# A change to a kernel

A Trainium2 kernel in raw Bass. Each change is traced through the code before it is run; then its result is given, and at the end why.

## The inputs

From the reference program:

~~~python
D_MODEL = 1024
BATCH = 1
SEQ = 512
DEPTH = 2
N_EVEN = (DEPTH + 1) // 2
N_ODD = DEPTH // 2
EPS = 1e-6
D_FF = 2816
N_MEM = 256
XA_HEADS = 4
XA_HEAD_DIM = D_MODEL // XA_HEADS
A_HEADS = 8
A_HEAD_DIM = 64
A_WIDTH = A_HEADS * A_HEAD_DIM
KV_RANK = 256
IDX_HEADS = 8
IDX_DIM = 64
TOPK_MAX = 256
Q_BLOCK = 128
B_WIDTH = D_MODEL - A_WIDTH
B_BLOCKS = 8
B_BLOCK_DIM = B_WIDTH // B_BLOCKS
CONV_W = 4
LRU_C = 8.0
EVEN_SPLITS = (A_WIDTH, KV_RANK, IDX_HEADS * IDX_DIM, IDX_DIM, IDX_HEADS, B_WIDTH, B_WIDTH)
EVEN_IN = sum(EVEN_SPLITS)
GLA_HEADS = 4
GLA_DK = D_MODEL // 2
GLA_DV = D_MODEL
GLA_DKH = GLA_DK // GLA_HEADS
GLA_DVH = GLA_DV // GLA_HEADS
GLA_GATE_RANK = 16
GLA_TAU = 16.0
GLA_CHUNK = 64
ODD_SPLITS = (GLA_DK, GLA_DK, GLA_DV, GLA_GATE_RANK, GLA_DV)
ODD_IN = sum(ODD_SPLITS)
N_FFN1_PRE, N_FFN1_POST, N_MIX_PRE, N_MIX_POST, N_XA_PRE, N_XA_POST, N_MEM_NORM, N_FFN2_PRE, N_FFN2_POST = range(9)
N_NORMS = 9
~~~

The reference program's inputs, by name, type and shape:

~~~text
x: float32 [1, 512, 1024]
mem: float32 [1, 256, 1024]
norms: float32 [2, 9, 1024]
ffn_w_gu: float32 [2, 2, 1024, 5632]
ffn_w_down: float32 [2, 2, 2816, 1024]
xa_w_q: float32 [2, 1024, 1024]
xa_w_kv: float32 [2, 1024, 2048]
xa_w_o: float32 [2, 1024, 1024]
ev_w_in: float32 [1, 1024, 2376]
ev_kv_norm: float32 [1, 256]
ev_w_uk: float32 [1, 256, 512]
ev_w_uv: float32 [1, 256, 512]
ev_conv_w: float32 [1, 4, 512]
ev_conv_b: float32 [1, 512]
ev_w_ra: float32 [1, 8, 64, 64]
ev_b_ra: float32 [1, 8, 64]
ev_w_ri: float32 [1, 8, 64, 64]
ev_b_ri: float32 [1, 8, 64]
ev_lam: float32 [1, 512]
ev_w_out: float32 [1, 1024, 1024]
od_w_in: float32 [1, 1024, 3088]
od_w_g2: float32 [1, 16, 512]
od_b_g: float32 [1, 512]
od_head_norm: float32 [1, 256]
od_w_out: float32 [1, 1024, 1024]
~~~

## The kernel

This version passes the check below. Parts that the changes do not touch are left out, as marked.

~~~python
import numpy as np
import concourse.bass as bass
from concourse import mybir
from contextlib import ExitStack
DM, SEQ, NMEM = 1024, 512, 256
DFF = 2816
P = 128
KT = DM // P
TT = SEQ // P
FT = DFF // P
MT = NMEM // P
EPS = 1e-6
UB = 8
# ... lines 14 to 16 left out
IH, ID = 8, 64
TOPK = min(256, SEQ // 4)
RANK = 256
LRUT = 512 // P
CONV = 4
GH, GDK, GDV = 4, 128, 256
# ... lines 23 to 26 left out
AHEAD = 4
# ... lines 28 to 42 left out
def unit_starts(parts):
    at, n = {}, 0
# ... lines 45 to 49 left out
def trunk(nc, parts, x, mem, wstream, cols, gains, post_gains, mem_gains, head_gain, w_ra, w_ri, w_g2, out):
    f32, f32r = mybir.dt.float32, mybir.dt.float32r
    ALU, ACT, AX = mybir.AluOpType, mybir.ActivationFunctionType, mybir.AxisListType
    U, _ = unit_starts(parts)
# ... lines 54 to 56 left out
    with ctx:
# ... lines 58 to 65 left out
        eps = sb("eps", [P, 2])
        h = sb("h", [P, TT, DM])
        f = sb("f", [P, TT, DM])
        x_hi = sb("x_hi", [P, KT, SEQ], f32r)
        x_lo = sb("x_lo", [P, KT, SEQ], f32r)
# ... lines 71 to 73 left out
        tmp = sb("tmp", [P, 4, SEQ])
# ... lines 75 to 122 left out
        with ExitStack() as own:
# ... lines 124 to 127 left out
            g_kr = part_sb("g_kr", [P, GH, SEQ])
            g_krt = part_sb("g_krt", [P, TT, GH, P])
            g_v = part_sb("g_v", [P, TT, DM])
            g_r = part_sb("g_r", [P, KT, SEQ])
# ... lines 132 to 134 left out
            g_S = part_sb("g_S", [P, GH, 3, GDV])
# ... lines 136 to 139 left out
            g_st = part_sb("g_st", [P, 4, TT * GH])
            g_keep = part_sb("g_keep", [P, SEQ])
        ps = ctx.enter_context(nc.psum_tensor("ps", [P, 8, SEQ], f32))
        def bank(b):
            return ps[:, b, :]
        w_in = [sem("w_in0"), sem("w_in1")]
        w_hi_ready = sem("w_hi_ready")
        w_ready = sem("w_ready")
        w_free = sem("w_free")
# ... lines 149 to 167 left out
        o_full = sem("o_full")
# ... lines 169 to 171 left out
        p_free = sem("p_free")
        v_ready = sem("v_ready")
# ... lines 174 to 194 left out
        g_names = ["z_full", "z", "abs", "exp", "ln", "G", "e", "qk", "krT", "krt", "att_full", "att", "u_full",
                   "S", "o_full", "osq", "root", "on", "oT", "y", "y_hi", "y_ready", "w2_in", "gain_in",
                   "mask", "keep", "zero"]
        gs = {n: sem("g_" + n) for n in g_names}
# ... lines 199 to 204 left out
        for i, (kind, _, _) in enumerate(parts):
            seg, k = UNITS[kind][-1]
            OUT.append((U[i, seg], k // 2))
        SLOT, LAST_USE, n = [], [], 0
        in_slot = {}
        for i, (kind, _, _) in enumerate(parts):
            for seg, k in UNITS[kind]:
                for q in range(k):
                    u = U[i, seg] + q
                    late = q - (k - late_units(i)) if seg in ("down", "out") else -1
                    if late >= 0:
                        SLOT.append(SLOTS + late)
                        LAST_USE.append(U[i, seg] + k // 2 + 2 * late + 1 if kind == "ffn" else U[i, "v"] + KT - 1)
# ... lines 218 to 227 left out
        def weights(u, at=slice(None)):
            s = SLOT[u]
            if s >= SLOTS:
                return w_late[:, 2 * (s - SLOTS), at], w_late[:, 2 * (s - SLOTS) + 1, at]
            return w_hi[:, s, at], w_lo[:, s, at]
        nffn = [sum(k == "ffn" for k, _, _ in parts[:i]) for i in range(NP)]
        ncross = [sum(k == "cross" for k, _, _ in parts[:i]) for i in range(NP)]
        PROJ = {"ffn": {}, "cross": {"k": KT, "q": KT},
                "even": {"q_idx": 4, "c_kv": 2, "kw_idx": 1, "x_b": 4, "uk": 4, "gate": 4, "q": 4},
                "gla": {"g_lr": 1, "q": 4, "k": 4, "r": KT}}
        PT0, n = {}, 0
        for i, (kind, _, _) in enumerate(parts):
            for seg, k in PROJ[kind].items():
# ... lines 241 to 248 stand in the diff
        ATO = {"ffn": 0, "cross": XH * 2, "even": AH // 2, "gla": 0}
        A0 = [sum(ATI[k] for k, _, _ in parts[:i]) for i in range(NP)]
        O0 = [sum(ATO[k] for k, _, _ in parts[:i]) for i in range(NP)]
        def split_hi(act, v):
            act.wait_ge(w_in[v % 2], (v // 2 + 1) * 16)
            if LAST_USE[v] is not None:
                act.wait_ge(w_free, LAST_USE[v] + 3)
            nc.scalar.activation(weights(v)[0], w_raw[:, v % 2, :], ACT.Copy).then_inc(w_hi_ready, 1)
        def split_lo(dve, v):
            dve.wait_ge(w_hi_ready, v + 1)
            wh, wl = weights(v)
            nc.vector.tensor_tensor(wl, w_raw[:, v % 2, :], wh.bitcast(f32), ALU.subtract).then_inc(w_ready, 1)
        def split_hi_in_loop(act, v, like):
            act.wait_ge(w_in[like % 2], v * 8 + (16 if like % 2 == 0 else 8))
            act.wait_ge(w_free, v - (SLOTS - 3))
            nc.scalar.activation(weights(like)[0], w_raw[:, like % 2, :], ACT.Copy).then_inc(w_hi_ready, 1)
        def split_lo_in_loop(dve, v, like):
            dve.wait_ge(w_hi_ready, v + 1)
            wh, wl = weights(like)
            nc.vector.tensor_tensor(wl, w_raw[:, like % 2, :], wh.bitcast(f32), ALU.subtract).then_inc(w_ready, 1)
        def three(dst, wh, wl, xh, xl, start, stop):
            nc.tensor.matmul(dst, wh, xh, start=start, stop=False)
            nc.tensor.matmul(dst, wh, xl, start=False, stop=False)
            return nc.tensor.matmul(dst, wl, xh, start=False, stop=stop)
        def unit_tile(pe, v, like, dst, xh, xl):
            pe.wait_ge(w_ready, v + 1)
            wh, wl = weights(like)
            for b in range(UB):
                at = slice(b * P, (b + 1) * P)
                last = three(dst, wh[:, at], wl[:, at], xh[:, b, :], xl[:, b, :], b == 0, b == UB - 1)
            last.then_inc(w_free, 1)
# ... lines 280 to 289 left out
        def _(sp):
# ... lines 291 to 294 left out
            with sp.Fori(1, NU // 2) as i:
                for s in range(2):
                    sp.wait_ge(w_ready, 2 * i + (s - 1))
                    sp.dma_start(w_raw[:, s:s + 1, :], wstream[bass.ds(2 * i + s, 1)].rearrange("o p c -> p o c"))\
                        .then_inc(w_in[s], 16)
            if NU % 2:
                sp.wait_ge(w_ready, NU - 2)
# ... lines 302 to 307 left out
        def _(pool):
            nc.gpsimd.memset(ident[:, :], 0.0).then_inc(consts, 1)
            nc.gpsimd.memset(ones[:, :], 1.0).then_inc(consts, 1)
            nc.gpsimd.memset(eps[:, 0:1], EPS).then_inc(consts, 1)
            nc.gpsimd.memset(eps[:, 1:2], 4 * EPS).then_inc(consts, 1)
# ... lines 313 to 315 left out
            def even(i):
# ... lines 317 to 331 left out
                for c in range(LRUT):
                    pool.wait_ge(p_free, PT0[i, "x_b"] + c + 3)
# ... lines 334 to 351 left out
            def gla(i):
# ... lines 353 to 371 left out
        def _(act):
# ... lines 373 to 376 left out
            act.sem_inc(p_free, 2)
            def post_square(i, hf, t):
                u0, nu = OUT[i]
                if t < TT - 1:
                    act.wait_ge(o_full, (TT - 1) * (2 * i + hf) + t + 1)
                else:
                    act.wait_ge(w_free, u0 + nu * (hf + 1) + 2)
                if TT * 2 * i + TT * hf + t > 0:
                    act.wait_ge(o_sq, TT * (2 * i + hf) + t)
                at = 24 + 4 * hf + t
                nc.scalar.activation(tmp[:, 0, :], bank(4 * (1 - hf) + t), ACT.Square,
                                     scale=(2.0 if parts[i][0] == "ffn" else 1.0) / 32,
                                     accum_out=stat[:, i + 1, at:at + 1]).then_inc(o_sq, 1)
# ... lines 390 to 392 left out
            def post_mean(i, t):
                if feeds_selection(i):
                    act.wait_ge(full_ssq, TT * (i - 1) + t + 1)
                    bias = eps[:, 1:2]
                else:
                    act.wait_ge(half_ssq, sum(not feeds_selection(k) for k in range(1, i + 1)))
                    act.wait_ge(o_sq, TT * (2 * i - 1) + t + 1)
                    bias = stat[:, i, t:t + 1]
                nc.scalar.activation(stat[:, i, 4 + t:5 + t], stat[:, i, 28 + t:29 + t], ACT.Sqrt,
                                     bias=bias).then_inc(post_root, 1)
            def norm(i):
# ... lines 404 to 406 left out
                def square(t):
# ... lines 408 to 413 left out
                    nc.scalar.activation(tmp[:, 0:2, :].rearrange("p a b -> p (a b)"), h[:, t, :], ACT.Square,
                                         scale=1.0 / 32, accum_out=stat[:, i, 12 + t:13 + t]).then_inc(h_sq, 1)
                    act.wait_ge(h_sq, TT * i + t + 1)
                    nc.scalar.activation(stat[:, i, 16 + t:17 + t], stat[:, i, 12 + t:13 + t], ACT.Sqrt,
                                         bias=eps[:, 0:1]).then_inc(pre_root, 1)
                def upper(t):
                    for b in range(2):
                        act.wait_ge(xT_ready, 2 * TT * i + 2 * t + b + 1)
                        nc.scalar.activation(x_hi[:, 4 * b:4 * b + 4, t * P:(t + 1) * P],
                                             bank(4 + 2 * (t % 2) + b).rearrange("p (k c) -> p k c", k=4),
                                             ACT.Copy).then_inc(x_hi_ready, 1)
                def key(k):
                    u = U[i, "k"] + k
                    act.wait_ge(w_free, u + 3)
                    nc.scalar.activation(c_kT[:, k, :], bank((PT0[i, "k"] + k) % 2)[:, 0:NMEM], ACT.Copy)\
                        .then_inc(p_free, 1)
# ... lines 430 to 478 left out
            def ffn(i):
                n0, u0 = nffn[i] * FT, U[i, "gate_up"]
                act.preload_act_table(ACT.Silu)
                with act.Fori(0, FT // 2) as it:
                    for jj in range(2):
                        j = 2 * it + jj
                        split_hi_in_loop(act, 2 * j + (u0 + AHEAD), u0 + 2 * jj + AHEAD)
                        act.wait_ge(w_free, 2 * j + (u0 + 4))
                        act.wait_ge(act_ready, j + (n0 + 1))
                        nc.scalar.activation(tmp[:, jj, :], bank(2 * jj), ACT.Silu).then_inc(silu_ready, 1)
# ... lines 489 to 502 left out
            def mem_norm(i):
# ... lines 504 to 509 left out
                nc.scalar.activation(c_stat[:, 4:4 + MT], c_stat[:, 0:MT], ACT.Sqrt, scale=1.0 / DM,
                                     bias=eps[:, 0:1]).then_inc(mem_root, 1)
# ... lines 512 to 539 left out
            def project(i, seg, n, dst, w=SEQ, func=ACT.Copy, at=0, first=0):
                u0, t0 = U[i, seg], PT0[i, seg]
                for j in range(first, n):
                    act.wait_ge(w_free, j + (u0 + 3))
                    nc.scalar.activation(dst[:, j, at:at + w], proj_bank(i, t0 + j)[:, 0:w], func).then_inc(p_free, 1)
                    split_hi(act, j + (u0 + AHEAD))
# ... lines 546 to 548 left out
            def attend(i, heads, p, st, scale, slots, out_banks, nk, direct, beside=None):
                a0, o0 = A0[i], O0[i]
                N = heads * TT
                for step in range(N + 1):
                    if step < N:
                        act.wait_ge(at_sm, a0 + step + 1)
# ... lines 555 to 557 left out
                        nc.scalar.activation(dst, bank(step % 2)[:, 0:w] if direct else dst,
                                             ACT.Exp, bias=st[:, c + 1:c + 2], scale=scale,
                                             accum_out=st[:, c + 2:c + 3]).then_inc(at_e, 1)
# ... lines 561 to 571 left out
            def upper_out(i, g, o, slots):
                k, b, idx = slots(g, o)
                act.wait_ge(at_o, O0[i] + idx + 1)
                nc.scalar.activation(x_hi[:, k, :], bank(b), ACT.Copy).then_inc(at_ohi, 1)
            def cross(i, upper):
                for hf in range(2):
# ... lines 578 to 582 left out
                    act.wait_ge(w_free, U[i, "v"] + 4 * hf + 6)
                    nc.scalar.activation(c_v[:, :, hf * SEQ:(hf + 1) * SEQ], ps[:, 2 - 2 * hf:4 - 2 * hf, :], ACT.Copy)\
                        .then_inc(v_ready, 1)
# ... lines 586 to 589 left out
            def even(i):
# ... lines 591 to 600 left out
                nc.scalar.activation(e_lam[:, 1, :], e_lam[:, 0, :], ACT.Exp, scale=-1.0).then_inc(e["lam_exp"], 1)
                project(i, "q_idx", 4, e_qi)
                project(i, "c_kv", 2, e_ck)
                act.wait_ge(p_free, PT0[i, "c_kv"] + 4)
                for k in range(2):
                    nc.scalar.activation(tmp[:, k, :], e_ck[:, k, :], ACT.Square).then_inc(e["sq"], 1)
                act.wait_ge(w_free, U[i, "kw_idx"] + 3)
# ... lines 608 to 610 left out
                nc.scalar.activation(e_wi[:, :], bank(b)[ID:ID + IH, :], ACT.Copy).then_inc(p_free, 1)
                split_units(i, "kw_idx", 1)
                def latent(n):
                    if n == 2:
                        act.wait_ge(e["ms"], 1)
                        nc.scalar.activation(e_t[:, 1, :], tmp[:, 2, :], ACT.Sqrt).then_inc(e["rs"], 1)
                    elif n in (12, 15):
                        k = (n - 12) // 3
                        act.wait_ge(e["ckn"], k + 1)
                        nc.scalar.activation(e_ck_hi[:, k, :], e_ck[:, k, :], ACT.Copy).then_inc(e["ck_hi"], 1)
                for n in range((TT - 1) * IH):
# ... lines 622 to 625 left out
                    nc.scalar.activation(tmp[:, n % 2, 0:w], bank(2 + n % 2)[:, 0:w], ACT.Relu).then_inc(e["relu"], 1)
# ... lines 627 to 629 left out
                for n in range(4):
                    if n < 3:
                        act.wait_ge(e["uk_full"], n + 1)
                    else:
                        act.wait_ge(w_free, U[i, "uk"] + 3)
                    nc.scalar.activation(e_kT[:, n, :], bank((PT0[i, "uk"] + n) % 2), ACT.Copy).then_inc(p_free, 1)
                split_units(i, "uk", 2)
                act.wait_ge(w_free, U[i, "uv"] + 3)
                nc.scalar.activation(e_v[:, :, :], ps[:, 4:8, :], ACT.Copy).then_inc(v_ready, 1)
                project(i, "gate", 4, e_gate)
                act.preload_act_table(ACT.Sigmoid)
                for n, (dst, bias) in enumerate(((f_r, COLS["b_ra"]), (f_i, COLS["b_ri"]))):
                    for c in range(LRUT):
                        act.wait_ge(e["gates"], n * LRUT + c + 1)
                        nc.scalar.activation(dst[:, c, :], bank(gate_bank[n * LRUT + c]), ACT.Sigmoid,
                                             bias=col[:, bias + c:bias + c + 1]).then_inc(e["sig"], 1)
# ... lines 646 to 648 left out
                for c in range(LRUT):
                    act.wait_ge(e["sig"], c + 1)
                    nc.scalar.activation(tmp[:, c, :], f_r[:, c, :], ACT.Exp, scale=e_lam[:, 7, c:c + 1])\
                        .then_inc(e["exp"], 1)
                    act.wait_ge(e["exp"], c + 1)
                    nc.scalar.activation(f_r[:, c, :], f_r[:, c, :], ACT.Tanh, scale=e_lam[:, 6, c:c + 1])\
                        .then_inc(e["tanh"], 1)
                project(i, "q", 2, e_qT)
                for c in range(LRUT):
                    nc.scalar.activation(e_gate[:, c, :], e_gate[:, c, :], ACT.Gelu_apprx_tanh).then_inc(e["gelu"], 1)
                project(i, "q", 4, e_qT, first=2)
                act.preload_act_table(ACT.Exp)
                def recurrence_steps(step):
                    if step == 11:
                        act.wait_ge(e["bv"], LRUT)
                        act.wait_ge(e["tanh"], LRUT)
                        for c in range(LRUT):
                            nc.scalar.activation(f_r[:, c, :], f_r[:, c, :], ACT.Sqrt, scale=4.0)\
                                .then_inc(e["sqrt"], 1)
                        act.preload_act_table(ACT.Exp)
                    c, k = divmod(step - 13, 5)
                    if k == 3 and 0 <= c < LRUT:
                        act.wait_ge(e["y"], c + 1)
                        nc.scalar.activation(x_hi[:, 4 + c, :], e_xc[:, c, :], ACT.Copy).then_inc(e["y_hi"], 1)
                attend(i, AH, e_p, e_st, AD ** -0.5, even_slots, 1, lambda t: t + 1, False, recurrence_steps)
                output(i, "out", KT // 2)
            def gla(i):
                nc.scalar.dma_start(g_w2[:, :], w_g2).then_inc(gs["w2_in"], 16)
                nc.scalar.dma_start(g_gain[:, :], head_gain.to_broadcast([P, GDV])).then_inc(gs["gain_in"], 16)
                act.preload_act_table_set("natural_log_exp_and_others")
                act.wait_ge(w_free, U[i, "g_lr"] + 3)
                nc.scalar.activation(g_lr[:, :], bank(PT0[i, "g_lr"] % 2)[0:GR, :], ACT.Copy).then_inc(p_free, 1)
                split_units(i, "g_lr", 1)
                project(i, "q", GH, g_q)
                for n in range(GH):
                    c = COLS["b_g"] + n
                    act.wait_ge(gs["z_full"], n + 1)
                    nc.scalar.activation(g_kr[:, n, :], bank(4 + n), ACT.Identity, bias=col[:, c:c + 1])\
                        .then_inc(gs["z"], 1)
                project(i, "k", GH, g_k)
                act.wait_ge(p_free, PT0[i, "k"] + GH + 2)
                act.preload_act_table_set("natural_log_exp_and_others")
                for n in range(GH):
# ... lines 692 to 695 left out
                    nc.scalar.activation(tmp[:, 0, :], g_kr[:, n, :], ACT.Abs).then_inc(gs["abs"], 1)
                    act.wait_ge(gs["abs"], n + 1)
                    nc.scalar.activation(tmp[:, 0, :], tmp[:, 0, :], ACT.Exp, scale=-1.0).then_inc(gs["exp"], 1)
                    act.wait_ge(gs["exp"], n + 1)
                    nc.scalar.activation(tmp[:, 0, :], tmp[:, 0, :], ACT.Ln, bias=1.0).then_inc(gs["ln"], 1)
                    if n == 2:
                        act.wait_ge(w_free, U[i, "v"] + 6)
                        nc.scalar.activation(g_v[:, :, 0:SEQ], ps[:, 4:8, :], ACT.Copy).then_inc(v_ready, 1)
                    act.wait_ge(gs["G"], 2 * n + 2)
                    if n > 0:
                        act.wait_ge(gs["qk"], 3 * n)
                    nc.scalar.activation(g_t[:, 0, :], tmp[:, 2, :], ACT.Exp, scale=1.0 / 16)
                    nc.scalar.activation(g_t[:, 1, :], tmp[:, 2, :], ACT.Exp, scale=-1.0 / 16).then_inc(gs["e"], 1)
                    nc.scalar.activation(tmp[:, 3, :], tmp[:, 3, :], ACT.Exp, scale=1.0 / 16).then_inc(gs["e"], 1)
# ... lines 710 to 734 stand in the diff
                        nc.scalar.activation(x_hi[:, 4 * b:4 * b + 4, T * P:(T + 1) * P],
                                             tmp[:, 2 * (T % 2) + b, :].rearrange("p (k c) -> p k c", k=4), ACT.Copy)\
                            .then_inc(gs["y_hi"], 1)
                output(i, "out", KT // 2)
            for i in range(NP):
                upper = norm(i)
                if parts[i][0] == "ffn":
                    ffn(i)
                elif parts[i][0] == "cross":
# ... lines 744 to 746 left out
                else:
                    gla(i)
# ... lines 749 to 751 left out
        def _(dve):
# ... lines 753 to 766 left out
            def post(i, t):
                inv, ms, root = stat[:, i, 8 + t:9 + t], stat[:, i, 28 + t:29 + t], stat[:, i, 4 + t:5 + t]
                if feeds_selection(i):
# ... lines 770 to 776 left out
                    link(nc.vector.tensor_tensor(inv, inv, root, ALU.mult))
                else:
                    store_half(i - 1, 1, t)
                    dve.wait_ge(post_root, TT * (i - 1) + t + 1)
                    link(nc.vector.reciprocal(inv, root))
# ... lines 782 to 784 left out
            def norm(i):
                def scale(t):
                    inv, ms, root = stat[:, i, 20 + t:21 + t], stat[:, i, 12 + t:13 + t], stat[:, i, 16 + t:17 + t]
                    if feeds_selection(i):
# ... lines 789 to 792 left out
                        link(nc.vector.tensor_tensor(inv, inv, root, ALU.mult))
# ... lines 794 to 924 left out
            def project(i, seg, n):
                split_units(i, seg, n)
# ... lines 927 to 929 left out
            def attend(i, heads, p, pT, st, scale, slots, out_banks, nk, bias, beside=None):
# ... lines 931 to 939 left out
                for step in range(N + 2):
                    if step < N:
                        w = nk(step % TT) * P
                        c = (step % 4) * 4
                        dve.wait_ge(at_s, a0 + step + 1)
                        if step >= 3:
                            dve.wait_ge(at_t, a0 + step - 2)
                        if bias is None:
                            link(nc.vector.tensor_reduce(st[:, c:c + 1], bank(step % 2)[:, 0:w], AX.X, ALU.max))
                        else:
                            link(nc.vector.tensor_tensor_reduce(
                                out=p[:, step % 3, 0:w], in0=bank(step % 2)[:, 0:w], in1=bias(step % TT),
                                scale=1.0, scalar=-3.0e38, op0=ALU.add, op1=ALU.max, accum_out=st[:, c:c + 1]))
# ... lines 953 to 982 left out
            def even(i):
# ... lines 984 to 1027 left out
                for n in range((TT - 1) * IH):
# ... lines 1029 to 1031 left out
                    wh = e_w[:, b + 1, hd:hd + 1]
# ... lines 1033 to 1052 left out
                def factor(c, k):
                    T, R = f_r[:, c, :], tmp[:, c, :]
# ... lines 1055 to 1073 left out
                def recurrence(step):
                    if step < 12:
                        for n in (2 * step - 4, 2 * step - 3):
                            factor(n // 5, n % 5)
                    c, k = divmod(step - 13, 5)
                    if not 0 <= c < LRUT:
                        return
                    if k == 0:
                        dve.wait_ge(e["sqrt"], c + 1)
                        link(nc.vector.tensor_tensor(e_t[:, 0, :], f_r[:, c, :], tmp[:, c, :], ALU.mult))
# ... lines 1084 to 1094 left out
                    else:
                        dve.wait_ge(e["y_hi"], c + 1)
                        nc.vector.tensor_tensor(x_lo[:, 4 + c, :], e_xc[:, c, :], x_hi[:, 4 + c, :].bitcast(f32),
# ... lines 1098 to 1101 left out
                output(i, "out", KT // 2)
            def gla(i):
                split_units(i, "g_lr", 1)
                project(i, "q", GH)
                project(i, "k", GH)
                dve.wait_ge(gs["keep"], 2)
                for n in range(GH):
                    z = g_kr[:, n, :]
# ... lines 1110 to 1113 left out
                    link(nc.vector.scalar_tensor_tensor(tmp[:, 1, :], z, 0.0, tmp[:, 0, :], ALU.min, ALU.subtract))
                    nc.vector.tensor_tensor_scan(tmp[:, 2, :], g_keep[:, :], tmp[:, 1, :], 0.0, ALU.mult, ALU.add)\
                        .then_inc(gs["G"], 1)
                    dve.wait_ge(gs["G"], 2 * n + 1)
                    G = tmp[:, 2, :].rearrange("p (c t) -> p c t", t=CH)
                    nc.vector.tensor_tensor(tmp[:, 3, :].rearrange("p (c t) -> p c t", t=CH),
                                            G[:, :, CH - 1:CH].to_broadcast([P, SEQ // CH, CH]), G, ALU.subtract)\
                        .then_inc(gs["G"], 1)
                    split_units(i, "v", 1, 2 * n + 1)
                    dve.wait_ge(p_free, PT0[i, "k"] + GH + 2)
                    dve.wait_ge(gs["e"], 2 * n + 2)
                    nc.vector.tensor_copy(g_dec[:, n, :],
                                          g_t[:, 0, :].rearrange("p (c t) -> p c t", t=CH)[:, :, CH - 1])
                    nc.vector.scalar_tensor_tensor(g_q[:, n, :], g_q[:, n, :], GDK ** -0.5, g_t[:, 0, :],
# ... lines 1128 to 1134 stand in the diff
                for w in range(TT * GH):
                    T, n = w // GH, w % GH
                    dve.wait_ge(gs["att_full"], w + 1)
                    if w >= 2:
                        dve.wait_ge(gs["o_full"], w - 1)
                    nc.vector.copy_predicated(g_att[:, w % 2, :], g_mask[:, :].bitcast(mybir.dt.int32),
                                              bank(w % 2)[:, 0:P]).then_inc(gs["att"], 1)
                    dve.wait_ge(gs["u_full"], w + 1)
                    for a in range(2):
# ... lines 1144 to 1156 stand in the diff
                mean(TT - 1)
                normed(TT - 1)
                for T in range(TT):
                    gated(i, T)
                output(i, "out", KT // 2)
            def mean(T):
                dve.wait_ge(gs["osq"], GH * (T + 1))
                inv = g_st[:, 1, GH * T:GH * (T + 1)]
                link(nc.vector.tensor_scalar(inv, g_st[:, 0, GH * T:GH * (T + 1)], 1.0 / GDV, EPS, ALU.mult, ALU.add))
                link(nc.vector.reciprocal(inv, inv))
            def normed(T):
                if T == 0:
                    dve.wait_ge(gs["gain_in"], 16)
                dve.wait_ge(gs["root"], T + 1)
                at = slice(GH * T, GH * (T + 1))
                link(nc.vector.tensor_tensor(g_st[:, 2, at], g_st[:, 1, at], g_st[:, 3, at], ALU.mult))
                for n in range(GH):
                    o = f[:, T, n * GDV:(n + 1) * GDV]
                    nc.vector.scalar_tensor_tensor(o, o, g_st[:, 2, T * GH + n:T * GH + n + 1], g_gain[:, :],
                                                   ALU.mult, ALU.mult).then_inc(gs["on"], 1)
            def gated(i, T):
                if T >= 2:
                    dve.wait_ge(gs["y_ready"], 2 * (T - 1))
                for b in range(2):
                    dve.wait_ge(gs["oT"], 2 * T + b + 1)
                    if T == 0 and b == 0:
                        dve.wait_ge(p_free, PT0[i, "r"] + KT + 2)
                    y = tmp[:, 2 * (T % 2) + b, :].rearrange("p (k c) -> p k c", k=4)
                    nc.vector.tensor_tensor(y, bank(2 * (T % 2) + b).rearrange("p (k c) -> p k c", k=4),
                                            g_r[:, 4 * b:4 * b + 4, T * P:(T + 1) * P], ALU.mult).then_inc(gs["y"], 1)
                for b in range(2):
                    dve.wait_ge(gs["y_hi"], 2 * T + b + 1)
                    y = tmp[:, 2 * (T % 2) + b, :].rearrange("p (k c) -> p k c", k=4)
                    nc.vector.tensor_tensor(x_lo[:, 4 * b:4 * b + 4, T * P:(T + 1) * P], y,
                                            x_hi[:, 4 * b:4 * b + 4, T * P:(T + 1) * P].bitcast(f32),
                                            ALU.subtract).then_inc(gs["y_ready"], 1)
            for i in range(NP):
# ... lines 1194 to 1200 left out
                else:
                    gla(i)
            last_update()
        @block.tensor
        def _(pe):
            pe.sem_inc(w_free, 2)
# ... lines 1207 to 1216 left out
            def norm(i, banks):
                u0, h0 = U[i, UNITS[parts[i][0]][0][0]], SEQ // 2
                def half_unit(q, hf):
                    u = u0 + q
                    wh, wl = weights(u)
                    tokens = slice(hf * h0, (hf + 1) * h0)
                    pe.wait_ge(w_ready, u + 1)
                    if hf == 0 and i > 0:
                        pe.wait_ge(f_ready, TT * (2 * i - 1) + banks[q] + 1)
                    for b in range(UB):
                        if q == 0 and b % 4 == 0:
                            pe.wait_ge(x_ready, 2 * TT * i + TT * (hf + 1) - (1 if b == 0 else 0))
                        at = slice(b * P, (b + 1) * P)
# ... lines 1230 to 1241 left out
                for q in range(4):
                    half_unit(q, 1).then_inc(w_free, 1)
# ... lines 1244 to 1255 left out
            def output(i, seg, nu, src_hi, src_lo):
                u0, n0 = U[i, seg], nffn[i] * FT
                mem_next = i + 1 < NP and parts[i + 1][0] == "cross"
                def blocks(hf, q, t):
                    wh, wl = weights(u0 + hf * nu + q)
                    for j in range(2):
                        at = slice(j * SEQ, (j + 1) * SEQ)
# ... lines 1263 to 1266 left out
                for hf in range(2):
# ... lines 1268 to 1270 left out
                    for q in range(nu - late):
                        if parts[i][0] == "ffn":
                            pe.wait_ge(act_ready, n0 + 2 * q + 4)
                        pe.wait_ge(w_ready, u0 + hf * nu + q + 1)
                        for t in range(TT):
                            last = blocks(hf, q, t)
                            if q == nu - 1 and t < TT - 1:
                                last.then_inc(o_full, 1)
                        last.then_inc(w_free, 1)
                        if q == 1 and mem_next and hf == 1:
                            mem_turn(i)
                    if late:
                        pe.wait_ge(w_ready, u0 + (hf + 1) * nu)
                        for t in range(TT):
                            for q in range(nu - late, nu):
                                last = blocks(hf, q, t)
                                if t == TT - 1:
                                    last.then_inc(w_free, 1)
                                    if q == nu - 2 and i + 1 < NP:
                                        turn_x(i + 1, 1)
                            if t < TT - 1:
                                last.then_inc(o_full, 1)
# ... lines 1293 to 1298 left out
            def project_tile(i, seg, j, xh, xl, w=SEQ):
                u, t = U[i, seg] + j, PT0[i, seg] + j
                pe.wait_ge(p_free, t + 1)
                unit_tile(pe, u, u, proj_bank(i, t)[:, 0:w], xh, xl)
            def project(i, seg, n, xh, xl, w=SEQ, done=0):
                for j in range(done, n):
                    project_tile(i, seg, j, xh, xl, w)
            def values(i, seg, group, units, off, xh, xl, tiles, b0):
                for q in range(units):
                    v = U[i, seg] + off + q
                    pe.wait_ge(w_ready, v + 1)
                    for j in range(2):
                        wh, wl = weights(v, slice(j * SEQ, (j + 1) * SEQ))
# ... lines 1312 to 1317 left out
                    last.then_inc(w_free, 1)
            def attend(i, heads, p, pT, nk, scores, mix, direct):
                a0 = A0[i]
                N = heads * TT
                for step in range(N + 4):
                    if step < N:
                        if step >= 2:
                            pe.wait_ge(at_e if direct else at_sm, a0 + step - 1)
                        scores(step // TT, step % TT, bank(step % 2)).then_inc(at_s, 1)
# ... lines 1327 to 1349 left out
            def cross(i):
# ... lines 1351 to 1360 left out
                pe.wait_ge(p_free, PT0[i, "k"] + KT + 2)
                values(i, "v", 1, 4, 4, c_mem_hi, c_mem_lo, MT, 0)
                pe.wait_ge(x_ready, 2 * TT * (i + 1))
                pe.wait_ge(v_ready, V0[i] + 2)
                project(i, "q", KT, x_hi, x_lo)
                pe.wait_ge(p_free, PT0[i, "q"] + KT + 2)
                pe.wait_ge(v_ready, V0[i] + 2)
# ... lines 1368 to 1383 left out
            def one_tile(i, seg):
                pe.wait_ge(p_free, PT0[i, seg] + 1)
                u = U[i, seg]
                unit_tile(pe, u, u, proj_bank(i, PT0[i, seg]), x_hi, x_lo)
            def even(i):
                t0 = PT0[i, "q_idx"]
                pe.wait_ge(p_free, t0 + 2)
# ... lines 1391 to 1397 left out
                pe.wait_ge(p_free, PT0[i, "kw_idx"] + 3)
# ... lines 1399 to 1410 left out
                project(i, "x_b", 4, x_hi, x_lo)
                pe.wait_ge(e["ck_ready"], 2)
                u = U[i, "uk"]
                pe.wait_ge(w_ready, u + 1)
                wh, wl = weights(u)
                for n in range(4):
                    pe.wait_ge(p_free, PT0[i, "uk"] + n + 1)
                    for k in range(2):
                        c = (2 * n + k) * P
                        last = three(bank((PT0[i, "uk"] + n) % 2), wh[:, c:c + P], wl[:, c:c + P],
                                     e_ck_hi[:, k, :], e_ck_lo[:, k, :], k == 0, k == 1)
                    last.then_inc(e["uk_full"] if n < 3 else w_free, 1)
                values(i, "uv", 0, 1, 0, e_ck_hi, e_ck_lo, TT, 4)
                project(i, "gate", 4, x_hi, x_lo)
                pe.wait_ge(e["bd"], 64)
                pe.wait_ge(v_ready, V0[i] + 1)
# ... lines 1427 to 1433 left out
                project(i, "q", 4, x_hi, x_lo)
                pe.wait_ge(p_free, PT0[i, "q"] + 4 + 2)
# ... lines 1436 to 1452 left out
                output(i, "out", KT // 2, x_hi, x_lo)
            def gla(i):
                t0 = PT0[i, "g_lr"]
                pe.wait_ge(p_free, t0 + 2)
                norm(i, (t0 % 2, 1 - t0 % 2, 2, 3))
                project(i, "q", GH, x_hi, x_lo, done=3)
                pe.wait_ge(gs["w2_in"], 16)
                for n in range(GH):
                    nc.tensor.matmul(bank(4 + n), g_w2[:, n * GDK:(n + 1) * GDK], g_lr[:, :], start=True, stop=True)\
                        .then_inc(gs["z_full"], 1)
                project(i, "k", GH, x_hi, x_lo)
                pe.wait_ge(gs["z"], GH)
                values(i, "v", 0, 4, 0, x_hi, x_lo, TT, 4)
# ... lines 1466 to 1481 stand in the diff
                    pe.wait_ge(gs["att"], w + 1)
                    pe.wait_ge(gs["S"], w + 1)
                    if w >= 2:
                        pe.wait_ge(gs["osq"], w - 1)
                    dst = bank(4 + w % 2)
                    nc.tensor.matmul(dst[:, 0:GDV], g_att[:, w % 2, :], g_v[:, T, n * GDV:(n + 1) * GDV],
                                     start=True, stop=False, skip_group_check=True)
                    for a in range(2):
                        c = 2 * T + a
                        if c == 0:
                            continue
                        last = nc.tensor.matmul(dst[a * CH:(a + 1) * CH, 0:GDV], g_q[:, n, c * CH:(c + 1) * CH],
                                                g_S[:, n, c % 3, :], start=False, stop=a == 1, skip_group_check=True)
                    last.then_inc(gs["o_full"], 1)
                for w in range(TT * GH + 1):
                    if w < TT * GH:
                        T, n = w // GH, w % GH
                        if w >= 2:
# ... lines 1500 to 1512 stand in the diff
                    pe.wait_ge(gs["on"], GH * (T + 1))
                    if T >= 2:
                        pe.wait_ge(gs["y"], 2 * (T - 1))
                    for b in range(2):
                        for k in range(4):
                            last = nc.tensor.transpose(bank(2 * (T % 2) + b)[:, k * P:(k + 1) * P],
                                                       f[:, T, (4 * b + k) * P:(4 * b + k + 1) * P], ident[:, :])
                        last.then_inc(gs["oT"], 1)
                pe.wait_ge(gs["y_ready"], 2 * TT)
                output(i, "out", KT // 2, x_hi, x_lo)
            for i in range(NP):
# ... lines 1524 to 1529 left out
                else:
                    gla(i)
def square_units(w):
    K, N = w.shape
    kb = -(-K // UW) * UB
    padded = np.zeros((kb * P, N), w.dtype)
    padded[:K] = w
    return padded.reshape(kb // UB, UB, P, N // P, P).transpose(3, 0, 2, 1, 4).reshape(-1, P, UW)
# ... lines 1538 to 1544 left out
def weight_stream(a, parts):
    units = []
    for kind, l, k in parts:
# ... lines 1548 to 1555 left out
        elif kind == "even":
            e = l // 2
            w = a["ev_w_in"][e]
            q, ckv, qi, ki, wi, gate, xb = np.split(w, np.cumsum([512, RANK, IH * ID, ID, IH, 512]), axis=1)
# ... lines 1560 to 1562 left out
            units += [uk, row_units(a["ev_w_uv"][e]), square_units(gate), square_units(q),
# ... lines 1564 to 1599 left out
~~~

## The check

Each version is built for the chip and then run in the instruction-level simulator with its race detector on. The run must end, and the outputs must be finite and agree with the reference within bounds. A version can fail by a data race, a semaphore race, a deadlock, NaN or inf, wrong values, a read of memory that it has not written, or a refusal by the build. The simulator fills memory that was never written with NaN and refuses most reads of bytes that still belong to an earlier tile. The race detector takes semaphore waits and drains, with what follows from them, as order. Queue order serves between TensorE's matmuls and transposes, except in the row-tile case below; on another engine it does not order a compute instruction's write after an earlier compute instruction's read, whatever the distance. It also counts as data races, when nothing orders them, two engines on one PSUM bank and 32-partition quadrant, reads included; two matmuls from different row tiles of one tiling mode into one bank and quadrant; and two Pool instructions in which different Q7 cores both read or both write the same 16 partitions, the cores being counted from each operand's start partition. A wait on an engine's compute instruction covers its earlier compute instructions. Most reads of SBUF or PSUM bytes last written under another tensor's name are refused, padding included.

## Change 1, to the kernel above

~~~diff
--- before.py
+++ after.py
@@ -241,8 +241,12 @@
                 PT0[i, seg] = n
                 n += k
         def proj_bank(i, t):
+            if parts[i][0] == "gla" and t >= PT0[i, "r"]:
+                return bank(6 + (t - PT0[i, "r"]) % 2)
             first = PT0[i, UNITS[parts[i][0]][0][0]]
             return bank(t - first if parts[i][0] in ("even", "gla") and t - first in (2, 3) else t % 2)
+        R_FIRST, R_BLOCKS = 2, 3
+        r_done = {(UB * (j + 1 - R_FIRST) - 1) // R_BLOCKS: j for j in range(R_FIRST, KT)}
         VG = {"ffn": 0, "cross": 2, "even": 1, "gla": 2}
         V0 = [sum(VG[k] for k, _, _ in parts[:i]) for i in range(NP)]
         ATI = {"ffn": 0, "cross": XH * TT, "even": AH * TT, "gla": 0}
@@ -710,25 +714,33 @@
                     split_units(i, "v", 1, 2 * n + 1)
                 act.wait_ge(w_free, U[i, "v"] + 10)
                 nc.scalar.activation(g_v[:, :, SEQ:2 * SEQ], ps[:, 0:4, :], ACT.Copy).then_inc(v_ready, 1)
+                act.preload_act_table(ACT.Silu)
+                def gate(j):
+                    act.wait_ge(w_free, U[i, "r"] + j + 3)
+                    nc.scalar.activation(g_r[:, j, :], proj_bank(i, PT0[i, "r"] + j), ACT.Silu).then_inc(p_free, 1)
+                    split_hi(act, U[i, "r"] + j + AHEAD)
+                for j in range(R_FIRST):
+                    gate(j)
                 for n in range(GH):
                     act.wait_ge(gs["krT"], n + 1)
-                    nc.scalar.activation(g_krt[:, :, n, :], bank(4 + n).rearrange("p (t c) -> p t c", t=TT), ACT.Copy)\
+                    nc.scalar.activation(g_krt[:, :, n, :], bank(n).rearrange("p (t c) -> p t c", t=TT), ACT.Copy)\
                         .then_inc(gs["krt"], 1)
-                act.preload_act_table(ACT.Silu)
-                project(i, "r", KT, g_r, func=ACT.Silu)
-                act.preload_act_table(ACT.Sqrt)
-                for w in range(TT * GH):
-                    T, n = w // GH, w % GH
-                    act.wait_ge(gs["o_full"], w + 1)
-                    nc.scalar.activation(f[:, T, n * GDV:(n + 1) * GDV], bank(4 + w % 2)[:, 0:GDV], ACT.Copy)
-                    if w > 0:
-                        act.wait_ge(gs["osq"], w)
-                    nc.scalar.activation(tmp[:, 2, 0:GDV], bank(4 + w % 2)[:, 0:GDV], ACT.Square,
-                                         accum_out=g_st[:, 0, w:w + 1]).then_inc(gs["osq"], 1)
-                    if n == GH - 1:
-                        act.wait_ge(gs["osq"], w + 1)
-                        nc.scalar.activation(g_st[:, 3, GH * T:GH * (T + 1)], g_st[:, 0, GH * T:GH * (T + 1)],
-                                             ACT.Sqrt, scale=1.0 / GDV, bias=eps[:, 0:1]).then_inc(gs["root"], 1)
+                for step in range(TT * GH + 1):
+                    w = step - 1
+                    if w >= 0:
+                        T, n = w // GH, w % GH
+                        act.wait_ge(gs["o_full"], w + 1)
+                        nc.scalar.activation(f[:, T, n * GDV:(n + 1) * GDV], bank(4 + w % 2)[:, 0:GDV], ACT.Copy)
+                        if w > 0:
+                            act.wait_ge(gs["osq"], w)
+                        nc.scalar.activation(tmp[:, 2, 0:GDV], bank(4 + w % 2)[:, 0:GDV], ACT.Square,
+                                             accum_out=g_st[:, 0, w:w + 1]).then_inc(gs["osq"], 1)
+                        if n == GH - 1:
+                            act.wait_ge(gs["osq"], w + 1)
+                            nc.scalar.activation(g_st[:, 3, GH * T:GH * (T + 1)], g_st[:, 0, GH * T:GH * (T + 1)],
+                                                 ACT.Sqrt, scale=1.0 / GDV, bias=eps[:, 0:1]).then_inc(gs["root"], 1)
+                    if step in r_done:
+                        gate(r_done[step])
                 for T in range(TT):
                     for b in range(2):
                         act.wait_ge(gs["y"], 2 * T + b + 1)
@@ -1128,7 +1140,8 @@
                                                    ALU.mult, ALU.mult).then_inc(gs["qk"], 1)
                     nc.vector.tensor_tensor(z, g_k[:, n, :], tmp[:, 3, :], ALU.mult).then_inc(gs["qk"], 1)
                     nc.vector.tensor_tensor(g_k[:, n, :], g_k[:, n, :], g_t[:, 1, :], ALU.mult).then_inc(gs["qk"], 1)
-                project(i, "r", KT)
+                for j in range(R_FIRST):
+                    split_lo(dve, U[i, "r"] + j + AHEAD)
                 dve.wait_ge(gs["qk"], 3 * GH)
                 dve.wait_ge(gs["zero"], 1)
                 dve.wait_ge(gs["mask"], 3)
@@ -1144,13 +1157,15 @@
                         c = 2 * T + a
                         if c == SEQ // CH - 1:
                             break
-                        new, up = g_S[:, n, (c + 1) % 3, :], bank(2 + 4 * a + w % 2)[:, 0:GDV]
+                        new, up = g_S[:, n, (c + 1) % 3, :], bank(2 + a)[:, 0:GDV]
                         if c == 0:
                             ins = nc.vector.tensor_copy(new, up)
                         else:
                             ins = nc.vector.scalar_tensor_tensor(new, g_S[:, n, c % 3, :], g_dec[:, n, c:c + 1], up,
                                                                  ALU.mult, ALU.add)
                         link(ins) if a == 0 and c != SEQ // CH - 2 else ins.then_inc(gs["S"], 1)
+                    if w in r_done:
+                        split_lo(dve, U[i, "r"] + r_done[w] + AHEAD)
                     if w % GH == GH - 1 and T > 0:
                         mean(T - 1)
                         normed(T - 1)
@@ -1466,16 +1481,29 @@
                 pe.wait_ge(p_free, PT0[i, "k"] + GH + 2)
                 values(i, "v", 1, 4, 4, x_hi, x_lo, TT, 0)
                 pe.wait_ge(v_ready, V0[i] + 1)
+                r0 = PT0[i, "r"]
+                def gate(n):
+                    j, b = divmod(n, UB)
+                    u = U[i, "r"] + j
+                    wh, wl = weights(u)
+                    if b == 0:
+                        pe.wait_ge(p_free, r0 + j + 1)
+                        pe.wait_ge(w_ready, u + 1)
+                    at = slice(b * P, (b + 1) * P)
+                    last = three(proj_bank(i, r0 + j), wh[:, at], wl[:, at], x_hi[:, b, :], x_lo[:, b, :],
+                                 b == 0, b == UB - 1)
+                    if b == UB - 1:
+                        last.then_inc(w_free, 1)
+                for n in range(R_FIRST * UB):
+                    gate(n)
+                pe.wait_ge(v_ready, V0[i] + 2)
                 for n in range(GH):
                     pe.wait_ge(gs["qk"], 3 * n + 2)
                     for t in range(TT):
-                        last = nc.tensor.transpose(bank(4 + n)[:, t * P:(t + 1) * P], g_kr[:, n, t * P:(t + 1) * P],
+                        last = nc.tensor.transpose(bank(n)[:, t * P:(t + 1) * P], g_kr[:, n, t * P:(t + 1) * P],
                                                    ident[:, :])
                     last.then_inc(gs["krT"], 1)
-                pe.wait_ge(v_ready, V0[i] + 2)
-                project(i, "r", KT, x_hi, x_lo)
                 pe.wait_ge(gs["krt"], GH)
-                pe.wait_ge(p_free, PT0[i, "r"] + KT + 2)
                 pe.wait_ge(gs["qk"], 3 * GH)
                 def mixed(w):
                     T, n = w // GH, w % GH
@@ -1500,13 +1528,15 @@
                             pe.wait_ge(gs["att"], w - 1)
                         nc.tensor.matmul(bank(w % 2)[:, 0:P], g_k[:, n, T * P:(T + 1) * P], g_q[:, n, T * P:(T + 1) * P],
                                          start=True, stop=True).then_inc(gs["att_full"], 1)
-                        if w >= 2:
-                            pe.wait_ge(gs["S"], w - 1)
+                        if w >= 1:
+                            pe.wait_ge(gs["S"], w)
                         for a in range(2):
                             rows = slice(a * CH, (a + 1) * CH)
-                            last = nc.tensor.matmul(bank(2 + 4 * a + w % 2)[:, 0:GDV], g_krt[rows, T, n, :],
+                            last = nc.tensor.matmul(bank(2 + a)[:, 0:GDV], g_krt[rows, T, n, :],
                                                     g_v[rows, T, n * GDV:(n + 1) * GDV], start=True, stop=True)
                         last.then_inc(gs["u_full"], 1)
+                        for n in range(R_BLOCKS * w, R_BLOCKS * (w + 1)):
+                            gate(R_FIRST * UB + n)
                     if w >= 1:
                         mixed(w - 1)
                 for T in range(TT):
~~~

### Trace

1. Hunks in order.
- Host: `proj_bank` sends gla tiles from `PT0[i, "r"]` on to banks 6 and 7; adds `R_FIRST`, `R_BLOCKS`, `r_done`.
- ScalarE: Silu preload moved; local `gate(j)`; r tiles 0 and 1 before the krt copies, which now read `bank(n)`; tiles 2 to 7 inside the output loop; Sqrt preload removed.
- VectorE, first: `project(i, "r", KT)` becomes two `split_lo`. Second: state updates read `bank(2 + a)`; later `split_lo` follow `r_done`.
- TensorE, first: block-wise `gate(n)`, 16 blocks before the transposes; transposes go to banks 0 to 3; waits on `v_ready` moved, on `p_free` removed. Second: wait `S >= w`, u matmuls into banks 2 and 3, three gate blocks per trip.

2. Schedule table. `(UB * (j + 1 - R_FIRST) - 1) // R_BLOCKS` for j = 2..7 gives 7//3, 15//3, 23//3, 31//3, 39//3, 47//3, so `r_done` is {2:2, 5:3, 7:4, 10:5, 13:6, 15:7}. Six distinct keys. TensorE runs 16 trips of 3 blocks = 48 = 6 units of 8, on top of 16 early ones. Unit j ends at block 8(j-1)-1, in the trip named by its key. All 64 blocks run once.

3. Name reuse on TensorE. The gate loop rebinds `n`, but it follows the u matmuls; `mixed` makes its own `T, n`, and the next trip recomputes both. Nothing reads the stale value.

4. Are banks 6 and 7 free for r tiles 0 and 1? They held the first v group, copied by `ps[:, 4:8, :]` with a `v_ready` increment. `pe.wait_ge(v_ready, V0[i] + 1)` stands before the first gate. `p_free >= r0+1` and `r0+2` follow from the initial 2 plus r0 tiles. For tile j, `p_free >= r0+j+1` means tile j-2 is copied, the last tenant of bank `6 + j%2`. Closed.

5. Do the accumulations survive interleaving? Unit 2 opens in bank 6 at trip 0, continues in trips 1 and 2, while att, u and mixed matmuls with `start=True` go to banks 0 to 5. The Trainium skill's PSUM page limits the clearing by a first matmul to the bank holding its output, by quadrants written. Units run one after another, so no second group opens in the same bank. Sums survive.

6. Transposes in banks 0 to 3. Those held the second v group, read by the `ps[:, 0:4, :]` copy; `v_ready >= V0[i] + 2` precedes the transposes. ScalarE copies bank n after `krT >= n+1`. TensorE's `krt >= GH` precedes any att write to banks 0, 1 or u write to 2, 3. The removed `p_free` wait guarded banks 0 and 1 when r lived there; r does not now.

7. u in banks 2 and 3 with one buffer. VectorE raises `S` once per w: for T < 3 on a = 1, with a = 0 linked; for T = 3 (c = 6) on a = 0, then c = 7 breaks. At w = 1 TensorE needs `S >= 1`, at w = 8 `S >= 8`, at w = 15 `S >= 15`: all reads of w-1 done before overwriting. At T = 3, bank 3 is written and not read. Row tiles: rows 0..63 always go to bank 2, rows 64..127 always to bank 3, so two row tiles of that mode do not share a bank. VectorE waits `u_full >= w+1` before raising S, so successive writes are also semaphore ordered, and so are the later oT transposes into bank 3, which follow the `S >= 16` wait in `mixed(15)`.

8. Could `S >= w` deadlock? VectorE step w-1 waits `att_full >= w` and `u_full >= w`, both issued in TensorE trip w-1, and `o_full >= w-2`, i.e. `mixed(w-3)`, issued in trip w-2. Its S increment comes before its `split_lo` and before `mean`. TensorE trip w can proceed.

9. ScalarE gates in the loop. Step 2: `o_full >= 2` is `mixed(1)`, in trip 2 after its blocks 6 to 8; `gate(2)` then waits `w_free >= U[r]+5`, raised at block 7. Step 7: `mixed(6)` and unit 4, block 23, both in trip 7. Step 15: `mixed(14)` and block 47 in trip 15. Those `mixed` need `att` and `S` up to the previous w, given before VectorE's `split_lo`. Step 16 has no gate and finishes w = 15.

10. VectorE splits. At w = 2, `split_lo(U[r]+6)` waits for the high part from ScalarE `gate(2)` at step 2, which needs only trip 2. At w = 15 it waits for step 15 likewise. At w = 7 `mean(0)` needs `osq >= 4`, from step 4. No cycle.

11. Are weights ready for TensorE? Units r+0..3 come from the v splits (U[v]+8..11); r+4 and r+5 from gates 0 and 1; r+6 split at w = 2, used at block 32, trip 10; r+7 split at w = 5, used at block 40, trip 13. `p_free` for unit 4 (block 16, trip 5) needs `gate(2)`, step 2; unit 5 (trip 8) step 5; unit 6 (trip 10) step 7; unit 7 (trip 13) step 10. All earlier. Both engines keep the unit order, so `w_hi_ready` and `w_ready` counts still name the right unit. The SP load of unit v waits `w_ready >= v-1`; for r+5 that is r+3, split in VectorE's n loop. Slot reuse is still guarded by `split_hi`'s `w_free` wait; each gate has finished unit r+j before splitting r+j+4, as `project` did. `SLOTS` itself is left out.

12. Early gates against qk. TensorE now runs 16 blocks before the krT transposes. VectorE's n loop waits on `G`, `e`, `p_free` for k and the v splits in the printed lines, not on `krT`, so nothing turns back. ScalarE reaches gates 0 and 1 after its own n loop, before krt; TensorE issues in that order too.

13. Activation tables. Silu now alternates with Square and Sqrt. A missing table would give wrong values, but the skill's ScalarE page says the back end places a load before every activation that needs one. Also, `recurrence_steps` issues Sqrt after an Exp preload without one of its own. Preloads set speed only.

14. Later readers. `g_r` is read in `gated` after `p_free >= PT0[i, "r"] + KT + 2`, which is still there and now carries the order. `x_hi` is overwritten only after `y`, hence after `oT`, whose transposes follow all gate matmuls on TensorE; `x_lo` after `y_hi`. Output writes banks 4 to 7 after `y_ready`, which follows that same `p_free` wait and `osq`, so banks 6 and 7 are evacuated.

15. Weighing. No fault found. The riskiest new access is the single-buffered u write into banks 2 and 3, closed by `pe.wait_ge(gs["S"], w)`; next is `g_r` filled during the loop, closed by the `p_free` wait in `gated`. Remaining doubt lies in left-out lines (slots, Pool's gla). The forecast is a pass.

Verdict before the run: it passes the check (chance of passing: 88 in 100).

### Result

The version passed the check. It also gave the right result on a Trainium2 chip.

## Why change 1 passed

A near version failed with a data race:

~~~text
PsumBankConflict: PSUM bank conflict (core 0): PE WRITE(ps) and the earlier PE WRITE(ps) both use PSUM bank 2, partitions 0-31, and nothing orders them: the earlier instruction is PE instruction #7548 and engine PE is only synchronized with PE instructions through #7546. PSUM collision: two Tensor Engine matmuls from different row tiles (stationary operands at SBUF partitions 0 and 64, tiling mode 64x128) write the same PSUM bank quadrant (partitions 0-127 and 0-127) without ordering. The PE array runs different row tiles of one tiling mode concurrently; on trn2 this is NRT error 1004 (PSUM_COLLISION) at 4 or more fp32 columns per matmul and silently wrong sums at 1-2 columns.
[cut]
~~~

From that version to this one:

~~~diff
--- before.py
+++ after.py
@@ -1158,5 +1158,5 @@
                         if c == SEQ // CH - 1:
                             break
-                        new, up = g_S[:, n, (c + 1) % 3, :], bank(2 + w % 2)[:, a * GDV:(a + 1) * GDV]
+                        new, up = g_S[:, n, (c + 1) % 3, :], bank(2 + a)[:, 0:GDV]
                         if c == 0:
                             ins = nc.vector.tensor_copy(new, up)
@@ -1529,9 +1529,9 @@
                         nc.tensor.matmul(bank(w % 2)[:, 0:P], g_k[:, n, T * P:(T + 1) * P], g_q[:, n, T * P:(T + 1) * P],
                                          start=True, stop=True).then_inc(gs["att_full"], 1)
-                        if w >= 2:
-                            pe.wait_ge(gs["S"], w - 1)
+                        if w >= 1:
+                            pe.wait_ge(gs["S"], w)
                         for a in range(2):
                             rows = slice(a * CH, (a + 1) * CH)
-                            last = nc.tensor.matmul(bank(2 + w % 2)[:, a * GDV:(a + 1) * GDV], g_krt[rows, T, n, :],
+                            last = nc.tensor.matmul(bank(2 + a)[:, 0:GDV], g_krt[rows, T, n, :],
                                                     g_v[rows, T, n * GDV:(n + 1) * GDV], start=True, stop=True)
                         last.then_inc(gs["u_full"], 1)
~~~

The easiest place to break is the pair of u matmuls. Their operands are `g_krt[rows, T, n, :]` with rows 0 to 63 for a = 0 and 64 to 127 for a = 1, so they are two row tiles, issued back to back with no wait between them. Queue order does not serve across row tiles of one tiling mode in one bank and quadrant. The line that keeps this right is `bank(2 + a)[:, 0:GDV]`: row tile 0 writes only bank 2, row tile 64 only bank 3.

The near version wrote both to `bank(2 + w % 2)`, in disjoint columns `a * GDV:(a + 1) * GDV`. The message names that: stationary operands at SBUF partitions 0 and 64, mode 64x128, both writing bank 2 unordered. Disjoint columns do not help, because the conflict is counted by bank and quadrant; the message states the rule, and the Trainium skill's PSUM page agrees.

Giving each row tile its own bank leaves one buffer per tile, so the wait had to tighten from `gs["S"], w - 1` to `gs["S"], w`: VectorE must have read trip w - 1 before trip w overwrites it. The kernel before the change kept the tiles apart with `bank(2 + 4 * a + w % 2)`.

The trace in hindsight. The forecast was right. Step 7 decided it: it separated the row tiles by bank and recounted `S`, one increment per w, including T = 3 where c = 7 breaks. The near version's message confirms that separation. Step 13's remark on `recurrence_steps` matches the printed code, and its argument rests on the back end placing the table loads, with which the right result on the chip agrees. Steps 11 and 15 rested on left-out `SLOTS` and Pool lines; the pass settles them for the simulator, and the chip's right result for that run.

To carry over. When a change moves matmuls whose stationary operands start at different row tiles of one tiling mode, check that a wait or an explicit drain orders their writes or that each row tile keeps its own PSUM bank, since disjoint columns do not suffice. If a bank of its own for each removes double buffering, check that the writer's wait for the reader tightens by one trip.
